# A change to a kernel

A Trainium2 kernel in Tile. Each change is traced through the code before it is run; then its result is given, and at the end why.

## The inputs

From the reference program:

~~~python
D_MODEL = 1024
BATCH = 1
SEQ = 512
DEPTH = 2
CHUNK = 64
N_MIXERS = 2
N_SB_LAYERS = (DEPTH + 1) // 2
N_TM_LAYERS = DEPTH // 2
SB_HEADS = 16
SB_HEAD_DIM = D_MODEL // SB_HEADS
SB_QBLOCK = 128
TM_CHUNK = 128
TM_GROUPS = 8
TM_GROUP_DIM = D_MODEL // TM_GROUPS
D_FF = -(-8 * D_MODEL // (3 * 256)) * 256
EPS = 1e-6
kernel_name = "hybrid_stickbreak_tokenmlp_swiglu"
_drawn_inputs = setup_inputs
def setup_inputs(seed: int = 0) -> dict:
    key = jax.random.key(seed)
    ks = jax.random.split(key, 24)
    D = D_MODEL
    def nrm(k, shape, s):
        return jax.random.normal(k, shape, jnp.float32) * s
    return {
        "x": nrm(ks[0], (BATCH, SEQ, D), 1.0),
        "c": nrm(ks[1], (BATCH, D), 1.0),
        "mix_ada_w": nrm(ks[2], (DEPTH, D, 3 * D), 0.5 * D ** -0.5),
        "mix_ada_b": nrm(ks[3], (DEPTH, 3 * D), 0.02),
        "mix_pre_g": 1.0 + nrm(ks[4], (DEPTH, D), 0.02),
        "mix_post_g": 1.0 + nrm(ks[5], (DEPTH, D), 0.02),
        "sb_w_qkv": nrm(ks[6], (N_SB_LAYERS, D, 3 * D), D ** -0.5),
        "sb_w_o": nrm(ks[7], (N_SB_LAYERS, D, D), D ** -0.5),
        "tm_w_in": nrm(ks[8], (N_TM_LAYERS, D, 2 * D), D ** -0.5),
        "tm_ln_g": 1.0 + nrm(ks[9], (N_TM_LAYERS, D), 0.02),
        "tm_w_s": nrm(ks[10], (N_TM_LAYERS, TM_GROUPS, TM_CHUNK, TM_CHUNK), TM_CHUNK ** -0.5),
        "tm_b_s": 1.0 + nrm(ks[11], (N_TM_LAYERS, TM_GROUPS, TM_CHUNK), 0.02),
        "tm_w_out": nrm(ks[12], (N_TM_LAYERS, D, D), D ** -0.5),
        "ffn_ada_w": nrm(ks[13], (DEPTH, D, 3 * D), 0.5 * D ** -0.5),
        "ffn_ada_b": nrm(ks[14], (DEPTH, 3 * D), 0.02),
        "ffn_pre_g": 1.0 + nrm(ks[15], (DEPTH, D), 0.02),
        "ffn_post_g": 1.0 + nrm(ks[16], (DEPTH, D), 0.02),
        "ffn_w_gate": nrm(ks[17], (DEPTH, D, D_FF), D ** -0.5),
        "ffn_w_up": nrm(ks[18], (DEPTH, D, D_FF), D ** -0.5),
        "ffn_w_down": nrm(ks[19], (DEPTH, D_FF, D), D_FF ** -0.5),
    }
def setup_inputs(seed=0):
    import zlib
    import numpy as np
    out = dict(_drawn_inputs(seed))
    spreads = {}
    factors = {'mix_pre_g': 5.84,
     'mix_post_g': 6.536,
     'tm_ln_g': 59.49,
     'tm_b_s': 52.241,
     'ffn_pre_g': 5.039,
     'ffn_post_g': 22.288}
    for name, (base, spread) in spreads.items():
        noise = np.random.default_rng([zlib.crc32(name.encode()), seed]).standard_normal(out[name].shape)
        drawn = base * np.exp(spread * noise) if base else spread * noise
        out[name] = __import__('jax').numpy.asarray(drawn.astype(out[name].dtype))
    for name, factor in factors.items():
        out[name] = (out[name] * factor).astype(out[name].dtype)
    return out
~~~

## The kernel

This version passes the check below.

~~~python
from contextlib import ExitStack
import numpy as np
import concourse.bass as bass
import concourse.tile as tile
from concourse import mybir
from concourse._compat import with_exitstack
F32 = mybir.dt.float32
F32R = mybir.dt.float32r
AF = mybir.ActivationFunctionType
ALU = mybir.AluOpType
P = 128
T = 512
NT = T // P
D = 1024
KD = D // P
DFF = 2816
KF = DFF // P
NPAIR = 8
EPS = 1e-6
BIG = -float(2.0**100)
@with_exitstack
def trunk(ctx: ExitStack, tc: tile.TileContext, A: dict, out: bass.AP):
    nc = tc.nc
    consts = ctx.enter_context(tc.tile_pool(name="consts", bufs=1))
    wraw = ctx.enter_context(tc.tile_pool(name="wraw", bufs=3))
    wpool = ctx.enter_context(tc.tile_pool(name="wpool", bufs=5))
    adap = ctx.enter_context(tc.tile_pool(name="adap", bufs=1))
    adas = ctx.enter_context(tc.tile_pool(name="adas", bufs=1))
    npool = ctx.enter_context(tc.tile_pool(name="npool", bufs=2))
    small = ctx.enter_context(tc.tile_pool(name="small", bufs=4))
    s4 = ctx.enter_context(tc.tile_pool(name="s4", bufs=24))
    psum = ctx.enter_context(tc.tile_pool(name="psum", bufs=1, space=bass.MemoryType.PSUM))
    uid = [0]
    last_sqrt = [None]
    def nm(s):
        uid[0] += 1
        return f"{s}_{uid[0]}"
    def slot(dt, name, a=2, b=512):
        return s4.tile([P, a, b], dt, tag="s4", name=nm(name))
    def bank(name, tag="b"):
        return psum.tile([P, 512], F32, tag=tag, bufs=6 if tag == "b" else 2, name=nm(name))
    pe = {"prev": None, "chain": False}
    def pe_op(b):
        if pe["chain"] and pe["prev"] is not None:
            tc.add_manual_dep(
                b.ins, pe["prev"].ins.name,
                mybir.DependencyInfo(mybir.DependencyClass.NoSync, mybir.DependencyReason.DATA),
                reason="order",
            )
        pe["prev"] = b
    def mm(o, l, r, start, stop):
        pe_op(nc.tensor.matmul(o, l, r, start=start, stop=stop, skip_group_check=True))
    def transpose(o, i):
        pe_op(nc.tensor.transpose(o, i, ident))
    def mm3(o, lh, ll, rh, rl, start, stop):
        mm(o, lh, rh, start, False)
        mm(o, lh, rl, False, False)
        mm(o, ll, rh, False, stop)
    def load(dst, src):
        nc.sync.dma_start(out=dst, in_=src)
    def split(hi, lo, src, hi_dve=False):
        if hi_dve:
            nc.vector.tensor_copy(hi, src)
        else:
            nc.scalar.activation(hi, src, AF.Copy)
        nc.vector.tensor_tensor(lo, src, hi.bitcast(F32), ALU.subtract)
    stream = []
    got = []
    LOOK = 3
    turn = [-1]
    wpools = [(wpool, 5)]
    def wemit():
        n = len(got)
        src, a, b, _ = stream[n]
        turn[0] = (turn[0] + 1) % sum(c for _, c in wpools)
        pool = wpools[0][0] if turn[0] < wpools[0][1] else wpools[1][0]
        raw = wraw.tile([P, a, b], F32, tag="raw", name=nm("raw"))
        load(raw[:], src)
        h = pool.tile([P, a, b], F32R, tag="wh", name=nm("wh"))
        l = pool.tile([P, a, b], F32R, tag="wl", name=nm("wl"))
        split(h[:], l[:], raw[:])
        got.append((h, l))
    taken = [0]
    def wget(src):
        n = taken[0]
        taken[0] += 1
        while len(got) < min(n + 1 + LOOK, len(stream)):
            wemit()
        assert stream[n][3] == src, (stream[n][3], src)
        return got[n]
    def wadd(key, a, b, *idx):
        ap = A[key]
        stream.append((ap[idx], a, b, (key,) + idx))
    wadd("wv", 2, 512, 0, 0)
    wadd("wqk", 8, P, 0, 0)
    wadd("wqk", 8, P, 0, 1)
    for j in range(1, 4):
        wadd("wv", 2, 512, 0, j)
    for j in range(4):
        wadd("wv", 2, 512, 1, j)
    for i in range(1, NPAIR):
        wadd("wqk", 8, P, i, 0)
        wadd("wqk", 8, P, i, 1)
    for k in range(KD):
        wadd("wo", 1, D, k)
    for l in range(2):
        for f in range(KF):
            wadd("wgu", 8, P, l, f, 0)
            wadd("wgu", 8, P, l, f, 1)
        for f in range(KF):
            wadd("wdown", 1, D, l, f)
        if l == 0:
            for m in range(6):
                wadd("win_u", 8, P, m)
            for hf in range(2):
                for j in range(4):
                    wadd("win_v", 2, 512, hf, j)
            for m in range(6, KD):
                wadd("win_u", 8, P, m)
            for k in range(KD):
                wadd("wout", 1, D, k)
    cc = wraw.tile([P, 8, P], F32, tag="raw", name="cc")
    load(cc[:, 0:5, :], A["consts"])
    cT = consts.tile([P, KD], F32, name="cT")
    load(cT[:], A["c"])
    cols = consts.tile([P, 4, KD], F32, name="cols")
    load(cols[:], A["cols"])
    x0 = []
    for tt in range(NT):
        xt = slot(F32, "x0", 1, 1024)
        load(xt[:, 0, :], A["x"][tt * P : (tt + 1) * P, :])
        x0.append(xt[:, 0, :])
    identt = consts.tile([P, P], F32, name="identt")
    nc.vector.tensor_copy(identt[:], cc[:, 0, :])
    ident = identt[:]
    cr = consts.tile([P, 5, P], F32R, name="cr")
    nc.vector.tensor_copy(cr[:], cc[:, 0:5, :])
    ident_r, tri_r, mask_r, ones_r, mones_r = [cr[:, i, :] for i in range(5)]
    epsb = consts.tile([P, 1], F32, name="epsb")
    nc.vector.memset(epsb[:], EPS)
    oneb = consts.tile([P, 1], F32, name="oneb")
    nc.vector.memset(oneb[:], 1.0)
    sc = consts.tile([P, KD], F32, name="sc")
    nc.scalar.activation(sc[:], cT[:], AF.Silu)
    lng = cols[:, 3, :]
    def ada_acc_gen(box, src, n, nk, bias_row=None):
        acc = adas.tile([P, 512], F32, tag="acc", bufs=2, name=nm("acc"))
        box.append(acc)
        nc.gpsimd.memset(acc[:, :n], 0.0)
        if bias_row is not None:
            load(acc[0:1, :n], bias_row)
        for q in range(KD // nk):
            raw = wraw.tile([P, nk, n], F32, tag="raw", name=nm("rawada"))
            load(raw[:], src[q])
            for k in range(nk):
                kk = q * nk + k
                nc.vector.scalar_tensor_tensor(
                    acc[:, :n], raw[:, k, :], sc[:, kk : kk + 1], acc[:, :n], ALU.mult, ALU.add
                )
                yield
    def ada_acc(*a):
        box = []
        for _ in ada_acc_gen(box, *a):
            pass
        return box[0]
    def ada_block(s, part, b, dst):
        c = slice(b * 512, (b + 1) * 512)
        box = []
        yield from ada_acc_gen(
            box, A["ada"][s, part, b], 512, 2, A["adab"][s, part, b : b + 1, :]
        )
        acc = box[0]
        h = adas.tile([P, 512], F32R, tag="acch", name=nm("acch"))
        l = adas.tile([P, 512], F32R, tag="accl", name=nm("accl"))
        split(h[:], l[:], acc[:])
        yield
        yield
        ps = bank("adaps", "p")
        mm(ps[:], ones_r, h[:], True, False)
        mm(ps[:], ones_r, l[:], False, True)
        if part == 0:
            nc.scalar.activation(dst[:, c], ps[:], AF.Copy)
            return
        g = adas.tile([P, 512], F32, tag="gv", name=nm("gv"))
        row = A["pre_g"] if part == 1 else A["post_g"]
        load(g[:], row[s : s + 1, c].to_broadcast([P, 512]))
        if part == 1:
            nc.vector.scalar_tensor_tensor(dst[:, c], ps[:], 1.0, g[:], ALU.add, ALU.mult)
        else:
            nc.vector.tensor_tensor(dst[:, c], ps[:], g[:], ALU.mult)
    class Bg:
        def __init__(self, s):
            self.s = s
            self.G = adap.tile([P, D], F32, tag="G", name=nm("G"))
            if s < 3:
                self.A = adap.tile([P, D], F32, tag="A", name=nm("A"))
                self.B = adap.tile([P, D], F32, tag="B", name=nm("B"))
            self.gen = self.run()
        def run(self):
            s = self.s
            for b in range(2):
                if s < 3:
                    yield from ada_block(s + 1, 1, b, self.A)
                    yield from ada_block(s + 1, 0, b, self.B)
                yield from ada_block(s, 2, b, self.G)
        def step(self, n=1):
            for _ in range(n):
                if next(self.gen, self) is self:
                    return
    def rms(parts, name):
        ss = small.tile([P, 1], F32, tag="ss", name=nm("ss"))
        if len(parts) == 2:
            nc.vector.tensor_tensor(ss[:], parts[0], parts[1], ALU.add)
            src = ss[:]
        else:
            src = parts[0]
        sd = small.tile([P, 1], F32, tag="sd", name=nm("sd"))
        last_sqrt[0] = nc.scalar.activation(
            sd[:], src, AF.Sqrt, bias=epsb[:], scale=1.0 / D
        )
        r = small.tile([P, 1], F32, tag="r", name=nm("r"))
        nc.vector.reciprocal(r[:], sd[:])
        return r
    def new_hT():
        return [
            (slot(F32R, "hTh"), slot(F32R, "hTl")) for _ in range(KD // 2)
        ]
    def hTk(hT, k, lo, n):
        h, l = hT[k // 2]
        return h[:, k % 2, lo : lo + n], l[:, k % 2, lo : lo + n]
    def boundary(s, tt, y, bg, xin, hT):
        sq = small.tile([P, 2], F32, tag="sq", name=nm("sq"))
        t = npool.tile([P, D], F32, tag="n", name=nm("t"))
        for hf in range(2):
            nc.scalar.activation(
                t[:, hf * 512 : (hf + 1) * 512], y[hf][:], AF.Square,
                accum_out=sq[:, hf : hf + 1],
            )
        r2 = rms([sq[:, 0:1], sq[:, 1:2]], "r2")
        for hf in range(2):
            c = slice(hf * 512, (hf + 1) * 512)
            nc.vector.scalar_tensor_tensor(
                t[:, c], y[hf][:], r2[:, 0:1], bg.G[:, c], ALU.mult, ALU.mult
            )
        x = xin[tt]
        nc.vector.tensor_tensor(x[:], x[:], t[:], ALU.add)
        if s == 3:
            load(out[tt * P : (tt + 1) * P, :], x[:])
            return
        h = t
        sx = small.tile([P, 1], F32, tag="sx", name=nm("sx"))
        nc.scalar.activation(h[:], x[:], AF.Square, accum_out=sx[:])
        r1 = rms([sx[:]], "r1")
        nc.vector.scalar_tensor_tensor(h[:], x[:], r1[:, 0:1], bg.A[:], ALU.mult, ALU.mult)
        nc.vector.tensor_tensor(h[:], h[:], bg.B[:], ALU.add)
        for q in range(2):
            ps = bank("tp")
            for k in range(4):
                kk = q * 4 + k
                transpose(ps[:, k * P : (k + 1) * P], h[:, kk * P : (kk + 1) * P])
            for k2 in range(2):
                th, tl = hT[q * 2 + k2]
                src = ps[:, k2 * 256 : (k2 + 1) * 256].rearrange("p (a b) -> p a b", a=2)
                split(
                    th[:, :, tt * P : (tt + 1) * P], tl[:, :, tt * P : (tt + 1) * P], src
                )
    def out_proj(s, nk, get_act, wkey, J, bg, xin, hT, nxt=(), pre=None):
        y = [[None, None] for _ in range(NT)]
        def step(k, tt, a, w, halves=(0, 1)):
            for hf in halves:
                if k == 0:
                    y[tt][hf] = bank("y", "p" if tt == 3 else "b")
                mm3(
                    y[tt][hf][:],
                    a[0][:, tt * P : (tt + 1) * P], a[1][:, tt * P : (tt + 1) * P],
                    w[0][:, 0, hf * 512 : (hf + 1) * 512],
                    w[1][:, 0, hf * 512 : (hf + 1) * 512],
                    k == 0, k == nk - 1,
                )
        npre = 0
        if pre is not None:
            npre, y[3] = len(pre["w"]), pre["y"]
        for k in range(nk - J):
            a = get_act(k)
            w = pre["w"][k] if k < npre else wget(wkey(k))
            for tt in range(NT - (k < npre)):
                step(k, tt, a, w)
        tail = [(k, get_act(k), wget(wkey(k))) for k in range(nk - J, nk)]
        if hT is not None and not hT:
            hT.extend(new_hT())
        for tt in range(NT):
            for hf in range(2):
                for k, a, w in tail:
                    step(k, tt, a, w, (hf,))
            if tt < 2:
                boundary(s, tt, y[tt], bg, xin, hT)
        for n, tt in enumerate((2, 3)):
            if nxt:
                nxt[n]()
            boundary(s, tt, y[tt], bg, xin, hT)
        for f in nxt[2:]:
            f()
    bg = Bg(0)
    b1 = consts.tile([P, KD], F32, name="b1")
    nc.vector.tensor_scalar(b1[:], cols[:, 0, :], 1.0, None, ALU.add)
    xhT = [slot(F32, "xhT") for _ in range(4)]
    for tt in range(NT):
        xt = x0[tt]
        junk = npool.tile([P, D], F32, tag="n", name=nm("junk"))
        sx = small.tile([P, 1], F32, tag="sx", name=nm("sx"))
        nc.scalar.activation(junk[:], xt, AF.Square, accum_out=sx[:])
        r1 = rms([sx[:]], "r1")
        nc.vector.tensor_scalar(xt, xt, r1[:, 0:1], None, ALU.mult)
        for q in range(2):
            ps = bank("tp0")
            for k in range(4):
                kk = q * 4 + k
                transpose(ps[:, k * P : (k + 1) * P], xt[:, kk * P : (kk + 1) * P])
            for k2 in range(2):
                nc.scalar.activation(
                    xhT[q * 2 + k2][:, :, tt * P : (tt + 1) * P],
                    ps[:, k2 * 256 : (k2 + 1) * 256].rearrange("p (a b) -> p a b", a=2),
                    AF.Copy,
                )
    hT = new_hT()
    Vh = [[slot(F32R, "Vh") for _ in range(2)] for _ in range(2)]
    Vl = [[slot(F32R, "Vl") for _ in range(2)] for _ in range(2)]
    def v_step(vb, hf, k, w):
        for tt in range(NT):
            a, b = hTk(hT, k, tt * P, P)
            mm3(vb[tt][:], a, b, w[0][:, k % 2, :], w[1][:, k % 2, :], k == 0, k == KD - 1)
    def v_evac(vb, hf):
        for tt in range(NT):
            split(Vh[hf][tt // 2][:, tt % 2, :], Vl[hf][tt // 2][:, tt % 2, :], vb[tt][:])
    vb = [bank("v0") for _ in range(NT)]
    pq0, pk0 = bank("pq"), bank("pk")
    onec = oneb[:, 0:1]
    def cols0(acc, off, k):
        ps = bank("ab0", "p")
        mm(ps[:, 0:1], acc[:, off : off + P], onec, True, True)
        mm(ps[:, 1:2], acc[:, off + P : off + 256], onec, True, True)
        Ac = small.tile([P, 1], F32, tag="Ac", name=nm("Ac"))
        Bc = small.tile([P, 1], F32, tag="Bc", name=nm("Bc"))
        nc.vector.tensor_scalar(
            Ac[:], ps[:, 0:1], b1[:, k : k + 1], cols[:, 2, k : k + 1], ALU.add, ALU.mult
        )
        nc.vector.tensor_scalar(Bc[:], ps[:, 1:2], cols[:, 1, k : k + 1], None, ALU.add)
        xk = xhT[k // 2][:, k % 2, :]
        nc.scalar.activation(xk, xk, AF.Identity, scale=Ac[:], bias=Bc[:])
        h, l = hTk(hT, k, 0, T)
        split(h, l, xk)
        return h, l
    wqk0 = None
    for k in range(KD):
        if k < 2:
            acc, off = ada_acc(A["ada0s"][k], 256, 4), 0
        elif k % 2 == 0:
            acc, off = ada_acc(A["ada0p"][k // 2 - 1], 512, 2), 0
        else:
            off = 256
        h, l = cols0(acc, off, k)
        if k % 2 == 0:
            wv = wget(("wv", 0, k // 2))
        v_step(vb, 0, k, wv)
        if wqk0 is None:
            wqk0 = (wget(("wqk", 0, 0)), wget(("wqk", 0, 1)))
        for w, pb in zip(wqk0, (pq0, pk0)):
            mm3(pb[:], w[0][:, k, :], w[1][:, k, :], h, l, k == 0, k == KD - 1)
    v_evac(vb, 0)
    bg.step(20)
    vb = [bank("v1") for _ in range(NT)]
    for k in range(KD):
        if k % 2 == 0:
            wv = wget(("wv", 1, k // 2))
        v_step(vb, 1, k, wv)
    v_evac(vb, 1)
    o8 = []
    with tc.tile_pool(name="att", bufs=1) as att, tc.tile_pool(name="att2", bufs=2) as att2:
        qk = {}
        def evac_q(i, pq):
            q = slot(F32R, "q")
            nc.scalar.activation(q[:, 0, :], pq[:], AF.Copy, scale=0.125)
            nc.vector.scalar_tensor_tensor(
                q[:, 1, :], pq[:], 0.125, q[:, 0, :].bitcast(F32), ALU.mult, ALU.subtract
            )
            qk[i] = [q]
        def evac_k(i, pk):
            kt = slot(F32R, "k")
            split(kt[:, 0, :], kt[:, 1, :], pk[:])
            qk[i].append(kt)
        early = {"y": [None, None], "w": []}
        def filler():
            for i in range(1, NPAIR):
                for e, evac in enumerate((evac_q, evac_k)):
                    pb = bank("pqk", "p")
                    w = wget(("wqk", i, e))
                    for k in range(KD):
                        h, l = hTk(hT, k, 0, T)
                        mm3(pb[:], w[0][:, k, :], w[1][:, k, :], h, l, k == 0, k == KD - 1)
                        if k == KD - 1:
                            evac(i, pb)
                        yield
            for k in range(NEARLY):
                w = wget(("wo", k))
                early["w"].append(w)
                for hf in range(2):
                    if k == 0:
                        early["y"][hf] = bank("y", "p")
                    c = slice(hf * 512, (hf + 1) * 512)
                    mm3(
                        early["y"][hf][:], o8[k][:, 0, 3 * P : T], o8[k][:, 1, 3 * P : T],
                        w[0][:, 0, c], w[1][:, 0, c], k == 0, False,
                    )
                    yield
        NEARLY = 4
        fgen = filler()
        def fill(n):
            for _ in range(n):
                next(fgen, None)
                bg.step(BGA)
        BGA = 1
        def attend(i):
            ob = []
            sps, zb = {}, {}
            vc = slice(i % 4 * P, (i % 4 + 1) * P)
            vhf = i // 4
            def layout(js):
                offs, N = {}, 0
                for j in js:
                    offs[j] = N
                    N += T - P * j
                return offs, N
            def scores(js):
                q, kt = qk[i]
                offs, N = layout(js)
                zs = [bank(f"z{js[0]}h0"), bank(f"z{js[0]}h1")]
                zb[js] = zs
                for j in js:
                    o, n = offs[j], T - P * j
                    ks = slice(j * P, (j + 1) * P)
                    for h in range(2):
                        r = slice(64 * h, 64 * h + 64)
                        mm3(
                            zs[h][:, o : o + n], kt[r, 0, ks], kt[r, 1, ks],
                            q[r, 0, j * P : T], q[r, 1, j * P : T], j == js[0], False,
                        )
                for h in range(2):
                    for j in js:
                        mm(zs[h][:, offs[j] : offs[j] + P], ident_r, mask_r, False, False)
                t = npool.tile([P, 2, 512], F32, tag="n", name=nm("t"))
                for h in range(2):
                    z = zs[h]
                    tn = t[:, h, :N]
                    nc.scalar.activation(tn, z[:, :N], AF.Abs)
                    with tc.issue_after(table.ins):
                        nc.scalar.activation(tn, tn, AF.Exp, scale=-1.0)
                    nc.scalar.activation(tn, tn, AF.Ln, bias=oneb[:])
                    nc.vector.scalar_tensor_tensor(tn, z[:, :N], 0.0, tn, ALU.max, ALU.add)
                    sp = att.tile(
                        [P, 2, N], F32R, tag=f"sp{js[0]}{h}",
                        bufs=2 if js[0] == 3 else 1, name=nm(f"sp{js[0]}h{h}"),
                    )
                    split(sp[:, 0, :], sp[:, 1, :], tn)
                    for j in js:
                        sps[j, h] = (sp, offs[j])
            avs = {}
            def weigh(js, h):
                offs, N = layout(js)
                z = zb[js][h]
                for p in range(2):
                    mm(z[:, :N], tri_r, sps[js[0], h][0][:, p, :], False, False)
                for j in js:
                    o, n = offs[j], T - P * j
                    for jj in range(3, j, -1):
                        spj, off = sps[jj, h]
                        for p in range(2):
                            mm(
                                z[:, o + (jj - j) * P : o + n], mones_r,
                                spj[:, p, off : off + T - P * jj], False, False,
                            )
                if h == 0:
                    avs["t"] = npool.tile([P, 2, 512], F32, tag="n", name=nm("a"))
                a = avs["t"]
                nc.scalar.activation(a[:, h, :N], z[:, :N], AF.Exp)
                ar = att2.tile([P, 2, 512], F32R, tag="ar", name=nm(f"ar{js[0]}h{h}"))
                split(ar[:, 0, :N], ar[:, 1, :N], a[:, h, :N], hi_dve=True)
                avs[js, h] = ar
            def values(js, h):
                offs, N = layout(js)
                ar = avs[js, h]
                if js[0] == 3:
                    ob.append(bank(f"av{h}"))
                for j in js:
                    o, n = offs[j], T - P * j
                    mm3(
                        ob[h][:, j * P : T],
                        Vh[vhf][j // 2][:, j % 2, vc], Vl[vhf][j // 2][:, j % 2, vc],
                        ar[:, 0, o : o + n], ar[:, 1, o : o + n],
                        js[0] == 3 and j == 3, j == 0,
                    )
            def finish():
                o = slot(F32R, "o")
                o8.append(o)
                for h in range(2):
                    r = slice(64 * h, 64 * h + 64)
                    split(o[r, 0, :], o[r, 1, :], ob[h][r, :])
            return scores, weigh, values, finish
        with tc.issue_after(last_sqrt[0].ins):
            table = nc.scalar.preload_act_table_set("natural_log_exp_and_others")
        pe["chain"] = True
        evac_q(0, pq0)
        evac_k(0, pk0)
        B31, B2, B0 = (3, 1), (2,), (0,)
        cur = attend(0)
        fill(4)
        cur[0](B31)
        fill(2)
        cur[0](B2)
        for i in range(NPAIR):
            scores, weigh, values, finish = cur
            fill(5)
            weigh(B31, 0)
            weigh(B31, 1)
            fill(2)
            weigh(B2, 0)
            weigh(B2, 1)
            values(B31, 0)
            values(B31, 1)
            scores(B0)
            values(B2, 0)
            values(B2, 1)
            fill(3)
            if i + 1 < NPAIR:
                cur = attend(i + 1)
                cur[0](B31)
            fill(2)
            weigh(B0, 0)
            weigh(B0, 1)
            fill(4)
            if i + 1 < NPAIR:
                cur[0](B2)
            values(B0, 0)
            values(B0, 1)
            finish()
        for _ in fgen:
            pass
        bg.step(99)
        pe["chain"] = False
    x = []
    for tt in range(NT):
        xt = slot(F32, "x", 1, 1024)
        load(xt[:, 0, :], A["x"][tt * P : (tt + 1) * P, :])
        x.append(xt[:, 0, :])
    wpool2 = ctx.enter_context(tc.tile_pool(name="wpool2", bufs=2))
    wpools.append((wpool2, 2))
    def act_split(src):
        t = slot(F32R, "as")
        split(t[:, 0, :], t[:, 1, :], src)
        return t[:, 0, :], t[:, 1, :]
    fpool = ctx.enter_context(tc.tile_pool(name="fpool", bufs=2))
    NH = 3
    class Ffn:
        def __init__(self, s, li, hT):
            self.s, self.li, self.hT = s, li, hT
            self.act = []
            self.ws = {}
        def w(self, f):
            if f not in self.ws:
                self.ws[f] = (wget(("wgu", self.li, f, 0)), wget(("wgu", self.li, f, 1)))
            return self.ws[f]
        def unit(self, f, lo, n):
            w = self.w(f)
            if n == T:
                g, u = bank("g"), bank("u")
                gp, up = g[:], u[:]
            else:
                g = bank("gu")
                gp, up = g[:, :n], g[:, n:]
            for pb, ww in ((gp, w[0]), (up, w[1])):
                for k in range(KD):
                    h, l = hTk(self.hT, k, lo, n)
                    mm3(pb, ww[0][:, k, :], ww[1][:, k, :], h, l, k == 0, k == KD - 1)
            if f // 2 == len(self.act):
                self.act.append(slot(F32, "act"))
            st = fpool.tile([P, 512], F32, tag="silu", name=nm("silu"))
            nc.scalar.activation(st[:, :n], gp, AF.Silu)
            nc.vector.tensor_tensor(
                self.act[f // 2][:, f % 2, lo : lo + n], st[:, :n], up, ALU.mult
            )
        def first(self):
            return [lambda f=f: self.unit(f, 0, 256) for f in range(NH)]
        def run(self, nhT, nxt):
            bg = Bg(self.s)
            for f in range(NH):
                self.unit(f, 256, 256)
            for f in range(NH, KF):
                self.unit(f, 0, T)
                bg.step(4)
            bg.step(99)
            out_proj(
                self.s, KF, lambda k: act_split(self.act[k // 2][:, k % 2, :]),
                lambda k: ("wdown", self.li, k), 4, bg, x, nhT, nxt,
            )
    gm = ctx.enter_context(tc.tile_pool(name="gm", bufs=1))
    u4 = []
    def u_unit(hT, m, lo, n, w):
        ub = bank("u")
        for k in range(KD):
            h, l = hTk(hT, k, lo, n)
            mm3(ub[:, :n], w[0][:, k, :], w[1][:, k, :], h, l, k == 0, k == KD - 1)
        if m // 2 == len(u4):
            u4.append(slot(F32, "u"))
        nc.scalar.activation(u4[m // 2][:, m % 2, lo : lo + n], ub[:, :n], AF.Gelu_apprx_tanh)
    NU = 6
    uw = {}
    def u_first(hT, ms):
        for m in ms:
            uw[m] = wget(("win_u", m))
            u_unit(hT, m, 0, 256, uw[m])
    def gmlp(hT, nhT, nxt):
        bg = Bg(2)
        wsr = wraw.tile([P, KD, P], F32, tag="raw", name="wsr")
        load(wsr[:], A["ws"])
        nc.gpsimd.memset(wsr[64:P, :, 0:64], 0.0)
        wsh = gm.tile([P, KD, P], F32R, name="wsh")
        wsl = gm.tile([P, KD, P], F32R, name="wsl")
        split(wsh[:], wsl[:], wsr[:])
        bsb = gm.tile([P, KD, P], F32, name="bsb")
        load(bsb[:].rearrange("p a b -> p (a b)"), A["bs"].to_broadcast([P, D]))
        for m in range(NU):
            u_unit(hT, m, 256, 256, uw[m])
            bg.step(2)
        vt = [slot(F32, "vt", 1, 1024) for _ in range(NT)]
        vn = []
        def v_mm(vb, tt, k, w):
            a, b = hTk(hT, k, tt * P, P)
            mm3(vb[tt][:], a, b, w[0][:, k % 2, :], w[1][:, k % 2, :], k == 0, k == KD - 1)
        def v_gelu(vb, tt, hf):
            nc.scalar.activation(
                vt[tt][:, 0, hf * 512 : (hf + 1) * 512], vb[tt][:], AF.Gelu_apprx_tanh
            )
        vb = [bank("v") for _ in range(NT)]
        for k in range(KD):
            if k % 2 == 0:
                wv = wget(("win_v", 0, k // 2))
            for tt in range(NT):
                v_mm(vb, tt, k, wv)
            bg.step(3)
        for tt in range(NT):
            v_gelu(vb, tt, 0)
        vb = [bank("v") for _ in range(NT)]
        for k in range(4):
            if k % 2 == 0:
                wv = wget(("win_v", 1, k // 2))
            for tt in range(NT):
                v_mm(vb, tt, k, wv)
            bg.step(3)
        tail = [wget(("win_v", 1, j)) for j in (2, 3)]
        for tt in range(NT):
            for k in range(4, KD):
                v_mm(vb, tt, k, tail[k // 2 - 2])
            v_gelu(vb, tt, 1)
            st = small.tile([P, 2, 6], F32, tag="bns", name=nm("bns"))
            for hf in range(2):
                nc.vector.bn_stats(st[:, hf, :], vt[tt][:, 0, hf * 512 : (hf + 1) * 512])
            mv = small.tile([P, 2], F32, tag="mv", name=nm("mv"))
            nc.vector.bn_aggr(mv[:], st[:])
            sd = small.tile([P, 1], F32, tag="sd", name=nm("sd"))
            nc.scalar.activation(sd[:], mv[:, 1:2], AF.Sqrt, bias=epsb[:])
            r = small.tile([P, 1], F32, tag="r", name=nm("r"))
            nc.vector.reciprocal(r[:], sd[:])
            nc.vector.tensor_scalar(
                vt[tt][:, 0, :], vt[tt][:, 0, :], mv[:, 0:1], r[:, 0:1], ALU.subtract, ALU.mult
            )
            vn.append((slot(F32R, "vnh", 1, 1024), slot(F32R, "vnl", 1, 1024)))
            split(vn[tt][0][:, 0, :], vn[tt][1][:, 0, :], vt[tt][:, 0, :])
        for m in range(NU, KD):
            u_unit(hT, m, 0, T, wget(("win_u", m)))
        for m in range(KD):
            um = u4[m // 2][:, m % 2, :]
            sv = bank("sv")
            for n in range(NT):
                mm3(
                    sv[:, n * P : (n + 1) * P],
                    vn[n][0][:, 0, m * P : (m + 1) * P], vn[n][1][:, 0, m * P : (m + 1) * P],
                    wsh[:, m, :], wsl[:, m, :], True, True,
                )
            t = fpool.tile([P, 512], F32, tag="silu", name=nm("svt"))
            nc.vector.scalar_tensor_tensor(
                t[:].rearrange("p (n t) -> p n t", n=NT),
                sv[:].rearrange("p (n t) -> p n t", n=NT), lng[:, m : m + 1],
                bsb[:, m : m + 1, :].to_broadcast([P, NT, P]), ALU.mult, ALU.add,
            )
            nc.vector.tensor_tensor(um, um, t[:], ALU.mult)
            bg.step(1)
        bg.step(99)
        out_proj(
            2, KD, lambda k: act_split(u4[k // 2][:, k % 2, :]), lambda k: ("wout", k),
            4, bg, x, nhT, nxt,
        )
    hT1, hT2, hT3 = [], [], []
    f0, f1 = Ffn(1, 0, hT1), Ffn(3, 1, hT3)
    hT1.extend(new_hT())
    out_proj(
        0, KD, lambda k: (o8[k][:, 0, :], o8[k][:, 1, :]), lambda k: ("wo", k),
        4, bg, x, hT1, f0.first(), early,
    )
    f0.run(
        hT2,
        [lambda a=a: u_first(hT2, range(a, a + 2)) for a in range(0, NU, 2)],
    )
    gmlp(hT2, hT3, f1.first())
    f1.run(None, ())
def _layout(i):
    f = np.ascontiguousarray
    def fout(w):
        m = w.shape[1] // P
        return w.reshape(KD, P, m, P).transpose(2, 1, 0, 3)
    def slabs(w):
        return w.reshape(-1, P, 1, w.shape[1])
    def vhalf(w):
        return w.reshape(4, 2, P, 2, 512).transpose(3, 0, 2, 1, 4)
    a = {}
    a["x"] = i["x"][0]
    a["c"] = i["c"][0].reshape(KD, P).T
    wqkv = i["sb_w_qkv"][0]
    a["wqk"] = np.stack([fout(wqkv[:, :D]), fout(wqkv[:, D : 2 * D])], 1)
    a["wv"] = vhalf(wqkv[:, 2 * D :])
    a["wo"] = slabs(i["sb_w_o"][0])
    a["wgu"] = np.stack(
        [
            np.stack([fout(i["ffn_w_gate"][l]), fout(i["ffn_w_up"][l])], 1)
            for l in range(2)
        ]
    )
    a["wdown"] = np.stack([slabs(i["ffn_w_down"][l]) for l in range(2)])
    a["win_u"] = fout(i["tm_w_in"][0][:, :D])
    a["win_v"] = vhalf(i["tm_w_in"][0][:, D:])
    a["wout"] = slabs(i["tm_w_out"][0])
    a["ws"] = i["tm_w_s"][0].transpose(2, 0, 1)
    a["bs"] = i["tm_b_s"][0].reshape(1, D)
    ada, adab = [], []
    for l in range(2):
        for n in ("mix", "ffn"):
            w, b = i[n + "_ada_w"][l], i[n + "_ada_b"][l]
            ada.append(w.reshape(4, 2, P, 3, 2, 512).transpose(3, 4, 0, 2, 1, 5))
            adab.append(b.reshape(3, 2, 512))
    a["ada"], a["adab"] = np.stack(ada), np.stack(adab)
    w = i["mix_ada_w"][0].reshape(KD, P, 3, KD, P)
    t = np.stack([w[:, :, 1], w[:, :, 0]], 3)
    s = t[:, :, :2].reshape(2, 4, P, 2, 256)
    a["ada0s"] = s.transpose(3, 0, 2, 1, 4)
    s = t[:, :, 2:].reshape(4, 2, P, 3, 512)
    a["ada0p"] = s.transpose(3, 0, 2, 1, 4)
    a["pre_g"] = np.stack([i["mix_pre_g"][0], i["ffn_pre_g"][0], i["mix_pre_g"][1], i["ffn_pre_g"][1]])
    a["post_g"] = np.stack(
        [i["mix_post_g"][0], i["ffn_post_g"][0], i["mix_post_g"][1], i["ffn_post_g"][1]]
    )
    b0 = i["mix_ada_b"][0]
    a["cols"] = np.stack(
        [
            b0[D : 2 * D].reshape(KD, P).T, b0[:D].reshape(KD, P).T,
            i["mix_pre_g"][0].reshape(KD, P).T, i["tm_ln_g"][0].reshape(KD, P).T,
        ],
        1,
    )
    r = np.arange(P)
    one = np.ones((P, P), np.float32)
    a["consts"] = np.stack(
        [
            np.eye(P, dtype=np.float32),
            np.where(r[:, None] >= r[None, :], -one, 0 * one),
            np.where(r[:, None] >= r[None, :], np.float32(BIG) * one, 0 * one),
            one,
            -one,
        ],
        1,
    )
    return {k: f(v) for k, v in a.items()}
def kernel(**inputs):
    import concourse.bacc as bacc
    from concourse.bass_utils import run_bass_kernel_spmd
    i = {k: np.asarray(v) for k, v in inputs.items()}
    nc = bacc.Bacc("TRN2", target_bir_lowering=False, num_devices=1, dynamic_dma_scratch_size=1024)
    arrays, aps = {}, {}
    for k, v in _layout(i).items():
        arrays["in_" + k] = v
        aps[k] = nc.dram_tensor("in_" + k, v.shape, mybir.dt.from_np(v.dtype), kind="ExternalInput").ap()
    out = nc.dram_tensor("out_0", (T, D), F32, kind="ExternalOutput").ap()
    with tile.TileContext(nc) as tc:
        trunk(tc, aps, out)
    r = run_bass_kernel_spmd(nc, [arrays], core_ids=[0])
    return r.results[0]["out_0"].reshape(1, T, D)
~~~

## The check

Each version is built for the chip and then run in the instruction-level simulator with its race detector on. The run must end, and the outputs must be finite and agree with the reference within bounds. A version can fail by a data race, a semaphore race, a deadlock, NaN or inf, wrong values, a read of memory that it has not written, or a refusal by the build. The simulator fills memory that was never written with NaN and refuses most reads of bytes that still belong to an earlier tile. Tile gives a tile its slot at its first write; tiles of one tag take their slots in the order in which the code first writes them, while other ready work may be reordered; a deadlock over slots is found when the kernel is built.

## Change 1, to the kernel above

~~~diff
--- before.py
+++ after.py
@@ -414,11 +414,13 @@
                     yield
         NEARLY = 4
         fgen = filler()
+        nfill = [0]
         def fill(n):
             for _ in range(n):
                 next(fgen, None)
-                bg.step(BGA)
-        BGA = 1
+                nfill[0] += 1
+                if nfill[0] % 3 == 0:
+                    bg.step(1)
         def attend(i):
             ob = []
             sps, zb = {}, {}
@@ -512,9 +514,9 @@
         evac_k(0, pk0)
         B31, B2, B0 = (3, 1), (2,), (0,)
         cur = attend(0)
-        fill(4)
+        fill(6)
         cur[0](B31)
-        fill(2)
+        fill(3)
         cur[0](B2)
         for i in range(NPAIR):
             scores, weigh, values, finish = cur
~~~

### Trace

1. The hunks in order.
 - Hunk 1: `fill` counts its trips in `nfill[0]` and calls `bg.step(1)` on every third trip, where it was one step per trip. This moves the background generator's `acc`, `acch`, `accl`, `gv`, raw loads and `bank("adaps", "p")` relative to the filler's `pqk` and early `y` banks, all on PSUM tag `p`.
 - Hunk 2: `fill(4)` becomes `fill(6)` and `fill(2)` becomes `fill(3)` before the pair loop. The prologue is now 9 trips, was 6.

2. Filler length. Pairs 1 to 7, two projections each, eight yields each: 7·16 = 112. Then `NEARLY = 4` times two halves gives 8 more, so 120. The loop does 5+2+3+2+4 = 16 trips per pair, 128 over eight; with the prologue 137.

3. Is `qk[i + 1]` present when `cur[0](B31)` reads it? Trips done there are 9 + 16i + 10 = 16i + 19, and 16(i+1) = 16i + 16 are needed. For i = 0: 19 against 16. For i = 3: 67 against 64. For i = 6: 115 against 112. There are three to spare.

4. Is `o8[k]` present for the early output projection? It starts on trip 113. Pair 6 starts after 9 + 96 = 105 trips, so trip 113 lies in pair 6, and `finish()` has run for pairs 0 to 5. The entries `o8[0]` to `o8[3]` exist. The weight stream order is also unchanged, since only the filler calls `wget` here: `wqk` pairs, then `wo`. The background generator loads through `raw` directly.

5. Background length. `ada_acc_gen` with nk = 2 yields 4·2 = 8 times, and two bare yields follow the split: 10 per block. With s = 0 there are six blocks, so 60 yields. Block m takes its PSUM bank on resume number 10m + 1, after its tenth yield. The last block (b = 1, part 2) writes `dst[:, c]` = `self.G` columns 512 to 1023 and takes its bank on resume 61.

6. Where do the resumes fall? `bg.step(20)` has used 20. The fill step number j comes at trip 3j. Block 2: resume 21, j = 1, trip 3. Block 5: resume 51, j = 31, trip 93. Block 6: resume 61, j = 41, trip 123. The total of 137 trips gives 45 steps, so resume 61 is reached in the loop, in pair 7's `fill(5)` (trips 122 to 126). Formerly it came on trip 41.

7. What holds tag `p` at trip 123? `bank` gives it `bufs=2`. Trip 113 executes `early["y"][hf] = bank("y", "p")` for hf = 0, trip 114 for hf = 1. Both are first written there, with k = 0 and `stop` False, and keep accumulating through trip 120. Earlier `pqk` and `adaps` tiles on the tag end with their evacuations. So from trip 114 both slots belong to the early `y` tiles.

8. When are they released? `y[3] = pre["y"]` in `out_proj` hands them on; tail matmuls k = 4..7 add to them, and `boundary(s, 3, ...)` reads them for the last time in `nc.vector.scalar_tensor_tensor(t[:, c], y[hf][:], r2[:, 0:1], bg.G[:, c], ...)`. The hf = 0 read uses G columns 0 to 511, already written by block 3. Could that bank alone come free in time? The hf = 0 read needs `r2`, which comes from the Square passes over both finished banks; they need the tail matmuls. Those come only after `boundary` for tt 0 and 1 in the code, and their `y` banks sit on tag `b`.

9. Does anything before the y[0] release truly need block 6? With tag `b` at 6 buffers, tt 0 to 2 take all six without waiting for G. However, each boundary reuses tag `n` (2 buffers): the tt = 3 `t` tile is the fourth in line and waits for the tt = 0 and 1 tiles to be released. The tt = 0 `t` is released after its hf = 1 product with `bg.G[:, 512:1024]`, which needs block 6's `adaps`. So the Square over early `y[0]`, which writes a `t` tile, cannot run. Block 6 waits for a `p` slot, the slot waits for boundary 3, and boundary 3 waits for block 6.

10. The PE chain tightens the ring. `pe["chain"]` is still True at trip 123, so pair 7's later matmuls are ordered behind block 6's `mm(ps[:], ones_r, h[:], ...)`; `o8[7]` then never completes, and the tail k = 7 matmul that closes `y[0]` needs it. The cycle is closed in two independent ways.

11. Forecast: step 3's margins and the stream order hold, but the last `adaps` bank is requested nine trips after both `p` banks went to tiles that cannot be freed without it. This holds on every schedule, so a slot deadlock found at build time is expected.

Verdict before the run: it deadlocks (chance of passing: 3 in 100).

### Result

The version deadlocked.

~~~text
DeadlockException: Deadlock detected!
Tile gv_649_3814 (needed by I-3815, InstDMACopy from kernel.py::60) is waiting for a slot of tag 'gv' of pool 'adas' (bufs=1); all of that tag's slots are held by gv_486_2732.
Tile acc_687_4041 (needed by I-4042, InstMemset from kernel.py::149) is waiting for a slot of tag 'acc' of pool 'adas' (bufs=2); all of that tag's slots are held by acc_622_3657, acc_650_3817.
Tile wh_469_2642 (needed by I-2644, InstActivation from kernel.py::65) is waiting for a slot of tag 'wh' of pool 'wpool' (bufs=5); all of that tag's slots are held by wh_390_2163, wh_417_2327, wh_431_2423, wh_456_2582, wh_461_2597.
Tile raw_525_2965 (needed by I-2966, InstDMACopy from kernel.py::60) is waiting for a slot of tag 'raw' of pool 'wraw' (bufs=3); all of that tag's slots are held by raw_468_2640, raw_476_2681, raw_522_2959.
Tile adaps_485_2729 (needed by I-2730, InstMatmult from kernel.py::52) is waiting for a slot of tag 'p' of pool 'psum' (bufs=2); all of that tag's slots are held by y_458_2586, y_459_2590.
If the tiles on a line above must be live at the same time, raise bufs= for their tag or give some of them another tag.
  line 792, in kernel: with tile.TileContext(nc) as tc:
~~~

## Trying a fix

Steps 6 to 9 found this fault: adaps_485_2729 is block 6's bank, y_458_2586 and y_459_2590 are the two early banks, and gv_486_2732 is block 6's row. Block 6 must precede trip 113; a period of two puts resume 61 at trip 82.

~~~diff
--- before.py
+++ after.py
@@ -420,5 +420,5 @@
                 next(fgen, None)
                 nfill[0] += 1
-                if nfill[0] % 3 == 0:
+                if nfill[0] % 2 == 0:
                     bg.step(1)
         def attend(i):
~~~

Banks of blocks 2 to 6 now fall on trips 2, 22, 42, 62 and 82, each beside one open pqk bank, so tag p suffices and the generator ends 31 trips before the early y banks. The longer prologue remains: q for pair i + 2 now precedes finish() of pair i, yet at pair 3 the s4 count is about 23 of 24. That slot margin is the main risk, and it looks sufficient. Chance of passing: 91 in 100.

The patched version passed the check.

The run confirms that alternate-trip steps clear the deadlock in the check; the patched version was not run on a chip. The patch cures the order, keeping the nine-trip prologue and the count in `nfill`, and gives up only the third-trip pace. "Block 6 must precede trip 113" asks slightly too much: a request on trip 113 comes after the hf = 0 bank and before the hf = 1 bank of trip 114, while the second `p` slot is still free. The forecast's s4 total was not measured. The `bg.step(99)` after the pair loop remains too late for any later `adaps` request, so a slower pace would need rechecking.

## Why change 1 failed

The deciding rule comes from the check's stated slot behaviour: tiles of one tag take slots in written order, and a slot must be released before reuse. Before the change, one background step per trip put the sixth block's bank request on trip 41, well ahead of the early accumulators. That order alone protected these lines; nothing in `ada_block` or `filler` enforces it.

On a chip. The build stops while the instructions are being ordered, so no program exists and nothing reaches a chip.

The trace in hindsight. The forecast was right. Steps 5 to 7 decided it, and step 10 closed the ring through the matmul chain. Recounted: 120 filler yields, 137 trips, 45 background steps, and a margin of 3 trips for each next pair; all agree. Step 9's second ring, through `bg.G` and tag `n`, follows from the code, but the message prints neither that ring nor the chain. The result settles the doubt in step 8 over an early release. The patched version passed with the same trip counts and the bank requests of blocks 2 to 6 all earlier, the last on trip 82 in place of trip 123.

To carry over. When a change slows or moves a background generator that shares a PSUM tag with long-lived accumulators, count the trip of its last bank request and compare it with the trip on which those accumulators take the tag's last slots. A request after that trip deadlocks only where none of those slots can be released without it. The same count serves any tag that short-lived tiles share with long-lived ones.
